# A change to a kernel

A Trainium2 kernel in raw Bass. Each change is traced through the code before it is run; then its result is given, and at the end why.

## The inputs

From the reference program:

~~~python
D_MODEL = 1024
BATCH = 1
SEQ = 512
DEPTH = 4
DEC_BATCH = 1
DEC_SEQ = 64
PAST_LEN = 256
CHUNK = 64
N_MIXERS = 3
N_SB = (DEPTH + 2) // 3
N_CONV = (DEPTH + 1) // 3
N_GLA = DEPTH // 3
SB_HEADS = 16
SB_HEAD_DIM = D_MODEL // SB_HEADS
SB_Q_BLOCK = 128
CONV_WIDTH = 3
GLA_HEADS = 4
GLA_KEY_DIM = D_MODEL // 2
GLA_VALUE_DIM = D_MODEL
GLA_DK = GLA_KEY_DIM // GLA_HEADS
GLA_DV = GLA_VALUE_DIM // GLA_HEADS
GLA_GATE_RANK = 16
GLA_GATE_NORMALIZER = 16.0
GLA_IN_DIM = 2 * GLA_KEY_DIM + 2 * GLA_VALUE_DIM + GLA_GATE_RANK
MLP_HIDDEN = 4 * D_MODEL
NORM_EPS = 1e-6
kernel_name = 'hybrid_stickbreak_shortconv_gla_stream_step'
_drawn_inputs = setup_inputs
def setup_inputs(seed: int = 0) -> dict:
    key = jax.random.key(seed)
    ks = jax.random.split(key, 24)
    f32 = jnp.float32
    def nrm(k, shape, scale=1.0):
        return jax.random.normal(k, shape, f32) * scale
    def w(k, shape, fan_in):
        return jax.random.normal(k, shape, f32) * (fan_in ** -0.5)
    def gain(k, shape):
        return 1.0 + 0.1 * jax.random.normal(k, shape, f32)
    return {
        'x_prompt': nrm(ks[0], (BATCH, SEQ, D_MODEL)),
        'x_sample': nrm(ks[1], (DEC_BATCH, DEC_SEQ, D_MODEL)),
        'cache_sb_k': nrm(ks[2], (N_SB, DEC_BATCH, PAST_LEN, SB_HEADS, SB_HEAD_DIM)),
        'cache_sb_v': nrm(ks[3], (N_SB, DEC_BATCH, PAST_LEN, SB_HEADS, SB_HEAD_DIM)),
        'state_conv': nrm(ks[4], (N_CONV, DEC_BATCH, CONV_WIDTH - 1, D_MODEL)),
        'state_gla': nrm(ks[5], (N_GLA, DEC_BATCH, GLA_HEADS, GLA_DK, GLA_DV), 0.5),
        'norm_mix': gain(ks[6], (DEPTH, D_MODEL)),
        'norm_mlp': gain(ks[7], (DEPTH, D_MODEL)),
        'sb_w_qkv': w(ks[8], (N_SB, D_MODEL, 3 * D_MODEL), D_MODEL),
        'sb_w_o': w(ks[9], (N_SB, D_MODEL, D_MODEL), D_MODEL),
        'conv_w_in': w(ks[10], (N_CONV, D_MODEL, 3 * D_MODEL), D_MODEL),
        'conv_w': w(ks[11], (N_CONV, CONV_WIDTH, D_MODEL), CONV_WIDTH),
        'conv_w_out': w(ks[12], (N_CONV, D_MODEL, D_MODEL), D_MODEL),
        'gla_w_in': w(ks[13], (N_GLA, D_MODEL, GLA_IN_DIM), D_MODEL),
        'gla_w_gk2': w(ks[14], (N_GLA, GLA_GATE_RANK, GLA_KEY_DIM), GLA_GATE_RANK),
        'gla_b_gk': nrm(ks[15], (N_GLA, GLA_KEY_DIM), 0.1),
        'gla_norm': gain(ks[16], (N_GLA, GLA_DV)),
        'gla_w_o': w(ks[17], (N_GLA, GLA_VALUE_DIM, D_MODEL), GLA_VALUE_DIM),
        'mlp_w_up': w(ks[18], (DEPTH, D_MODEL, MLP_HIDDEN), D_MODEL),
        'mlp_w_down': w(ks[19], (DEPTH, MLP_HIDDEN, D_MODEL), MLP_HIDDEN),
        'norm_final': gain(ks[20], (D_MODEL,)),
    }
def setup_inputs(seed=0):
    import zlib
    import numpy as np
    out = dict(_drawn_inputs(seed))
    spreads = {}
    factors = {}
    for name, (base, spread) in spreads.items():
        noise = np.random.default_rng([zlib.crc32(name.encode()), seed]).standard_normal(out[name].shape)
        drawn = base * np.exp(spread * noise) if base else spread * noise
        out[name] = __import__('jax').numpy.asarray(drawn.astype(out[name].dtype))
    for name, factor in factors.items():
        out[name] = (out[name] * factor).astype(out[name].dtype)
    return out
~~~

## The kernel

This version passes the check below. Parts that the changes do not touch are left out, as marked.

~~~python
from contextlib import ExitStack
import concourse.bass as bass
from concourse import mybir
F32 = mybir.dt.float32
F32R = mybir.dt.float32r
BF16 = mybir.dt.bfloat16
U8 = mybir.dt.uint8
ALU = mybir.AluOpType
ACT = mybir.ActivationFunctionType
P = 128
EPS = 1e-6
CLAMP = 2.0 ** 62
MASKED = -1e30
TRI = 8.0
D = 1024
KC = D // P
TP = 512
TS = 64
T = TP + TS
HALF = T // 2
NT = 5
SLAB = 256
HEADS = 16
HD = 64
# ... lines 25 to 30 left out
V_MIX, V_MLP, V_FIN, V_CONV, V_BG, V_GN, V_STATE, V_ROWS = 0, 32, 64, 72, 96, 100, 102, 118
# ... lines 32 to 38 left out
GH = 4
GDK, GDV = 128, 256
GT = GH * T
# ... lines 42 to 47 left out
def trunk(nc, x_prompt, x_sample, cache_sb_k, cache_sb_v, state_conv, state_gla, norm_mix, norm_mlp, sb_w_qkv, sb_w_o,
          conv_w_in, conv_w, conv_w_out, gla_w_in, gla_w_gk2, gla_b_gk, gla_norm, gla_w_o, mlp_w_up, mlp_w_down,
          norm_final, y_prompt, y_sample, sb_k_p, sb_v_p, sb_k_s, sb_v_s, conv_p, conv_s, gla_p, gla_s):
    with ExitStack() as ctx:
        def sb(name, shape, dt):
            return ctx.enter_context(nc.sbuf_tensor(name, shape, dt))
        def sem(name):
            return ctx.enter_context(nc.semaphore(name))
# ... lines 56 to 58 left out
        X = sb("X", [P, KC, T], F32)
# ... lines 60 to 63 left out
        ident = sb("ident", [P, P], F32)
        identb = sb("identb", [P, P], BF16)
        negones = sb("negones", [P, P], F32)
        tri = sb("tri", [P, P], F32)
        sums = sb("sums", [P, 2, P], F32R)
# ... lines 69 to 72 left out
        rank_raw = sb("rank_raw", [P, KC, 16], F32)
        dec = sb("dec", [P, GH, NT], F32)
        rt, rt_m, rt_l = (sb(n, [P, NT], F32) for n in ("rt", "rt_m", "rt_l"))
        e2 = sb("e2", [P, 2 * 580], F32)
        conv_y = sb("conv_y", [P, 578], F32)
# ... lines 78 to 83 left out
        mixs = passing("mixs", [P, 9216], F32)
        ahi = sb("ahi", [P, KC, T], F32R)
        alo = sb("alo", [P, KC, T], F32R)
        stg = passing("stg", [P, 9216], F32)
        rankw = passing("rankw", [P, 2, KC, P], F32R)
        hhi = sb("hhi", [P, KC, T], F32R)
        hlo = sb("hlo", [P, KC, T], F32R)
        duo = [ctx.enter_context(nc.psum_tensor(f"bank{i}", [P, D], F32)) for i in range(4)]
        bank = [duo[i // 2][:, 512 * (i % 2):512 * (i % 2) + 512] for i in range(8)]
# ... lines 93 to 97 left out
        slab_in = [sem("slab_in0"), sem("slab_in1")]
        w_hi = sem("w_hi")
        w_lo = sem("w_lo")
        chunk_done = sem("chunk_done")
        acc_free = sem("acc_free")
        sq_ready, ssq_add, xg_hi, xg_ready = sem("sq_ready"), sem("ssq_add"), sem("xg_hi"), sem("xg_ready")
        norm_sum, norm_v, norm_a = sem("norm_sum"), sem("norm_v"), sem("norm_a")
        hid_sq, hid_hi, hid_ready = sem("hid_sq"), sem("hid_hi"), sem("hid_ready")
        mix_hi, mix_ready = sem("mix_hi"), sem("mix_ready")
        x_in = [sem(f"x_in{i}") for i in range(NT)]
        vec_in, const_ready, pool_step = sem("vec_in"), sem("const_ready"), sem("pool_step")
        ident_ready, x_squared = sem("ident_ready"), sem("x_squared")
        tp_ready, ev_v, ev_a = sem("tp_ready"), sem("ev_v"), sem("ev_a")
        ck_in, cv_in = sem("ck_in"), sem("cv_in")
        z_ready, e_ready, l_ready, sp_ready = (sem(n) for n in ("z_ready", "e_ready", "l_ready", "sp_ready"))
        sp_hi, sp_lo, r_ready, a_ready, av_done = (sem(n) for n in ("sp_hi", "sp_lo", "r_ready", "a_ready", "av_done"))
        sbt_ready, sbt_v, sbt_a = sem("sbt_ready"), sem("sbt_v"), sem("sbt_a")
        u_ready, y_ready, g_ready, conv_pre = sem("u_ready"), sem("y_ready"), sem("g_ready"), sem("conv_pre")
        rank_in, wgk_in, gs_in = sem("rank_in"), sem("wgk_in"), sem("gs_in")
        rank_hi, rank_lo, rank_mm, gkl_ready, gk_mm, reset_ready = (sem(n) for n in
                                                                    ("rank_hi", "rank_lo", "rank_mm", "gkl_ready",
                                                                     "gk_mm", "reset_ready"))
        gate_n, gate_e, gate_c, gate_l, gate_m, gate_sum = (sem(n) for n in ("gate_n", "gate_e", "gate_c", "gate_l",
                                                                             "gate_m", "gate_sum"))
        og_e, og_c, og_l, og_m, og_s, og_g = (sem(n) for n in ("og_e", "og_c", "og_l", "og_m", "og_s", "og_g"))
        vt_tp, vt_v, vt_a = sem("vt_tp"), sem("vt_v"), sem("vt_a")
        kd_diff, kq_exp, qi_ready, kd_ready = (sem(n) for n in ("kd_diff", "kq_exp", "qi_ready",
# ... lines 125 to 132 stand in the diff
        y_ev, y_tp, y_raw, y_v, y_a, y_stored = (sem(n) for n in ("y_ev", "y_tp", "y_raw", "y_v", "y_a", "y_stored"))
        def cols(w):
            return w.rearrange("(k p) c -> p k c", p=P)
        mix_in = [cols(sb_w_qkv[0]), cols(conv_w_in[0]), cols(gla_w_in[0]), cols(sb_w_qkv[1])]
        mix_out = [cols(sb_w_o[0]), cols(conv_w_out[0]), cols(gla_w_o[0]), cols(sb_w_o[1])]
        def slabs(eng, count, body, peeled=0):
            for s in range(peeled):
# ... lines 140 to 144 left out
        CK = stg[:, 7168:9216].rearrange("p (j f) -> p j f", j=2)
        VT = mixs[:, 0:5120].rearrange("p (t f) -> p t f", t=NT)
        CV = mixs[:, 5120:7168].rearrange("p (j f) -> p j f", j=2)
        CKT = mixs[:, 7168:9216].rearrange("p (c k) -> p c k", c=KC)
        KT = flat(0, 8)[:, 0:4 * D].rearrange("p (t f) -> p t f", t=4)
        scr = flat(16, 24)
        def weighted(u):
            e = stg[:, (u + 1) * D:(u + 2) * D] if u < 3 else e2[:, 0:D] if u % 5 == 4 else scr[:, u % 5 * D:(u % 5 + 1) * D]
            return e.rearrange("p (e c) -> p e c", e=2)
        def parts(u):
            if u == UNITS - 1:
                both = split_q[:, 4 * T:8 * T]
            elif u % 4 == 3:
                both = split_r[:, 2 * D:4 * D]
            elif u % 4 == 2:
                both = hlo[:, :, :].rearrange("p c t -> p (c t)")[:, 2560:4608] if u < 12 else split_q[:, 0:4 * T]
            else:
                hi, lo = (w[:, 1].rearrange("p k c -> p (k c)")[:, u % 4 * D:(u % 4 + 1) * D] for w in (whi, wlo))
                return [v.rearrange("p (e c) -> p e c", e=2) for v in (hi, lo)]
            return [both[:, i * D:(i + 1) * D].rearrange("p (e c) -> p e c", e=2) for i in range(2)]
# ... lines 165 to 169 left out
        U = [e2[:, 580 * i:580 * i + 580] for i in range(2)]
        prompt, sample = slice(0, TP), slice(TP, T)
        def heads(t):
            return t.rearrange("p (h t) -> p h t", h=GH)
        def states(t):
            return t.rearrange("p (h e) -> p h e", h=GH)
        SS, SP_ = states(mixs[:, 5120:6144]), [states(mixs[:, 6144 + D * i:7168 + D * i]) for i in range(2)]
        Cs = stg[:, 0:GT]
        att = stg[:, GT:GT + 2048].rearrange("p (h t) -> p h t", h=GH)
# ... lines 179 to 191 stand in the diff
            if s == 4:
                return [(m, h) for h in range(GH + 1)]
            return [(s - 3, h) for h in ((0, 1), (2, 3, 4))[m] if h < GH or LEVELS[s - 3] != 64] if 5 <= s <= 10 else []
        def group(li, h):
            return 5 * li + h
        LEVEL_GROUPS = 5 * len(LEVELS) - 1
        G = big[:, 16:24, :]
# ... lines 199 to 201 left out
        def prompt_halves(t, h):
            v = t[:, h * T:h * T + TP].rearrange("p (b s) -> p b s", s=P)
            return v[:, :, 0:P // 2], v[:, :, P // 2:P]
        def peel(count, norm, last):
            return count if last or norm == 4 else 2 if norm is not None else 0
# ... lines 207 to 213 left out
        def _(sp):
            for t in range(NT):
                src = x_prompt[0, t * P:(t + 1) * P, :] if t < 4 else x_sample[0]
                n = P if t < 4 else TS
                sp.dma_start(flat(0, 9)[0:n, t * D:(t + 1) * D], src).then_inc(x_in[t], 16)
# ... lines 219 to 242 left out
            for t in range(NT):
                dst, n = (y_prompt[0, t * P:(t + 1) * P, :], P) if t < 4 else (y_sample[0], TS)
# ... lines 245 to 251 left out
        def _(pe):
# ... lines 253 to 431 left out
            def linear_hooks(s, m):
# ... lines 433 to 455 left out
                elif s >= 4:
                    for li, h in level_groups(s, m):
# ... lines 458 to 461 left out
                        elif li and h == 0:
                            pe.wait_ge(lv_q, li)
                            pe.wait_ge(lv_k, li)
# ... lines 465 to 468 left out
                        for i in range(4):
# ... lines 470 to 474 left out
                            mm = pe.matmul(b[0:P if h < GH else TS, i * w:(i + 1) * w], ks[:, at_:at_ + (P if h < GH else TS)],
                                           q, start=True, stop=True)
                        mm.then_inc(gl_mm, 1)
            def linear_attention(layer):
                base = first_slab(layer)
                def reuse(n):
                    if n >= 8:
                        pe.wait_ge(vt_a if n % 2 else vt_v, (n - 8) // 2 + 1)
                    return bank[(4 + n) % 8]
                pe.wait_ge(gl_cp, LEVEL_GROUPS)
                for n in range(10):
# ... lines 486 to 489 left out
                    for c in range(4):
                        mm = pe.transpose(b[0:w, c * P:(c + 1) * P], big[:, 8 + 4 * g + c, t * P:t * P + w], ident[:])
                    mm.then_inc(vt_tp, 1)
                pe.wait_ge(kd_ready, 1)
                for t in range(NT):
                    w, b = P if t < 4 else TS, reuse(10 + t)
# ... lines 496 to 543 stand in the diff
                return pe.transpose(bk[0:w, i:i + P], big[:, c, t * P:t * P + w], ident[:])
            def y_transposes(s, m):
                if (s, m) == (2, 0):
                    pe.wait_ge(y_ev, 4)
                    for t in range(4):
                        for c in range(4):
                            mm = y_chunk(t, c, bank[4 + t])
# ... lines 551 to 562 left out
            def tails_out_(s, m):
                if (s, m) == (0, 0):
                    pe.wait_ge(tails_ready, KC)
                    pe.transpose(bank[4][0:4 * KC, 0:P], tails[:].rearrange("p j i c -> p (j i c)"), ident[:]).then_inc(tails_tp, 1)
# ... lines 567 to 591 left out
            pe.wait_ge(ssq_add, 9 * 8 + KC)
            row_sums(ssq, True)
            pe.wait_ge(sq_ready, 8 * 8 + KC)
# ... lines 595 to 599 left out
        def _(act):
# ... lines 601 to 644 left out
            def token_squares(t):
                n = P if t < 4 else TS
                act.wait_ge(x_in[t], 16)
                act.activation(stg[0:n, 0:D], flat(0, 9)[0:n, t * D:(t + 1) * D], ACT.Square,
                               accum_out=x_sq[0:n, t:t + 1]).then_inc(x_squared, 1)
# ... lines 650 to 670 left out
            def keys_out(sb_index):
                def between(s, m):
                    for n in KEYS_AT[2 * s + m]:
                        if n % 2:
                            t, g = n // 2, n % 2
                            w = P if t < 4 else TS
                            dst = KT[:, t, g * 512:(g + 1) * 512] if t < 4 else e2[0:TS, g * 512:(g + 1) * 512]
# ... lines 678 to 727 left out
            def convolution(s, m):
                if s % 3 == 2:
                    c = 2 * (s // 3) + m
                    act.wait_ge(g_ready, c + 1)
                    act.activation(hhi[:, c, :], big[:, c, :], ACT.Copy).then_inc(mix_hi, 1)
            def decays(li):
                act.wait_ge(lv_l, li)
                act.wait_ge(lv_r, li)
# ... lines 736 to 738 left out
                act.activation(d, d, ACT.Exp, scale=1 / 16).then_inc(lv_e, 1)
            def linear_hooks(s, m):
                def gate_exp(r):
                    act.wait_ge(gate_n, r + 1)
                    act.activation(dt3[:, 2 * r:2 * r + 2, :], Cs3[:, 2 * r:2 * r + 2, :], ACT.Exp).then_inc(gate_e, 1)
                def gate_ln(r):
                    act.wait_ge(gate_c, r + 1)
                    d = dt3[:, 2 * r:2 * r + 2, :]
                    act.activation(d, d, ACT.Ln, bias=1.0).then_inc(gate_l, 1)
# ... lines 748 to 755 left out
                if s == 10 and m == 0:
                    act.wait_ge(gl_mm, group(7, 0))
                    act.activation(LV[0], Cs, ACT.Exp, scale=-1 / 16).then_inc(kq_exp, 1)
                    ends = Cs3[:, :, 0:TP].rearrange("p h (t s) -> p h t s", t=4)[:, :, :, P - 1]
                    act.activation(dec[:, :, 0:4], ends, ACT.Exp, scale=-1 / 16).then_inc(kq_exp, 1)
                    act.activation(dec[:, :, 4:5], Cs3[:, :, T - 1:T], ACT.Exp, scale=-1 / 16).then_inc(kq_exp, 1)
                if s == 11 and m == 0:
                    act.wait_ge(kd_diff, 1)
                    act.activation(LV[1], LV[1], ACT.Exp, scale=1 / 16).then_inc(kq_exp, 1)
                if 6 <= s <= 9 and m == 0:
                    r = s - 6
                    act.wait_ge(og_m, r + 1)
                    act.activation(sig[r % 2], sig[r % 2], ACT.Exp, scale=-1.0).then_inc(og_s, 1)
                if 5 <= s <= 8:
                    r = s - 5
                    if m == 0:
                        if r >= 2:
                            act.wait_ge(og_g, 2 * (r - 1))
                        act.wait_ge(acc_free, 2 * (first_slab(2) + s) + 4)
                        act.activation(sig[r % 2], G[:, 2 * r:2 * r + 2, :], ACT.Exp, scale=-1.0).then_inc(og_e, 1)
                    else:
                        act.wait_ge(og_c, r + 1)
                        act.activation(sig[r % 2], sig[r % 2], ACT.Ln, bias=1.0).then_inc(og_l, 1)
# ... lines 779 to 816 stand in the diff
                    w = P if t < 4 else TS
                    act.wait_ge(y_tp, t + 1)
                    act.activation(VT[0:w, t, 0:512], bank[4 + t % 4][0:w, :], ACT.Copy).then_inc(y_raw, 1)
            for layer in range(4):
                base = first_slab(layer)
                run(base, IN_SLABS, nothing, norm=2 * layer,
                    between=convolution if layer == 1 else linear_hooks if layer == 2 else None)
# ... lines 824 to 827 left out
                def residual(b, i, gain):
                    def epilogue(s, m):
                        act.wait_ge(ssq_add, 9 * i + 2 * s + m + 1)
                        act.wait_ge(acc_free, 2 * (b + s) + m + 5)
                        if gain is not None:
# ... lines 833 to 835 left out
                def hidden(b, g):
                    def epilogue(s, m):
                        act.wait_ge(acc_free, 2 * (b + s) + m + 5)
                        c = 2 * s + m
                        act.activation(sq_h[m], relu_t[m], ACT.Square).then_inc(hid_sq, 1)
                        act.activation(at(hhi, c), relu_t[m], ACT.Square).then_inc(hid_hi, 1)
# ... lines 842 to 856 left out
            act.activation(rt_l[:], rt_m[:], ACT.Ln).then_inc(norm_a, 1)
            act.wait_ge(norm_a, 2 * 8 + 1)
            act.activation(rt[:], rt_l[:], ACT.Exp, scale=-0.5).then_inc(norm_a, 1)
            act.wait_ge(norm_v, 5 * 8 + 5)
            for t in range(NT):
                w, bk = (P, bank[4 + t]) if t < 4 else (TS, bank[0])
                act.wait_ge(y_tp, NT + t + 1)
                act.activation(VT[0:w, t, 512:1024], bk[0:w, :], ACT.Copy, scale=rt[0:w, t:t + 1]).then_inc(y_a, 1)
        @block.vector
        def _(dve):
            dve.sem_inc(w_lo, 2)
            dve.sem_inc(acc_free, 4)
            def split(n, u):
                dve.wait_ge(w_hi, n + 1)
                dve.tensor_tensor(wlo[:, u], raw[:, u], whi[:, u].bitcast(F32), ALU.subtract).then_inc(w_lo, 1)
# ... lines 872 to 900 left out
            def inverse_root(i):
                dve.wait_ge(norm_sum, i + 1)
                for h in range(2):
                    ins = dve.tensor_scalar(ms[:, h * HALF:(h + 1) * HALF], bank[6 + h][:, 0:HALF], -1 / (TRI * D), EPS,
# ... lines 905 to 918 left out
            def project_out(layer):
                def epilogue(s, u, m):
                    if layer == 1 and isinstance(s, int) and (s, m) == (0, 0):
                        dve.wait_ge(kv_stored, 16 * 4)
                    for h in range(2):
                        hs = slice(h * HALF, (h + 1) * HALF)
                        dst, acc = part(big, in_chunk(layer, s, m), hs), bank[2 * m + h][:, 0:HALF]
                        if layer in (0, 3) and 2 * s + m < 8:
                            ins = dve.scalar_tensor_tensor(dst, acc, HD ** -0.5, rstd[:, hs], ALU.mult, ALU.mult)
                        elif layer == 2 and 2 * s + m < GH:
                            ins = dve.scalar_tensor_tensor(dst, acc, float(GDK) ** -0.5, rstd[:, hs], ALU.mult, ALU.mult)
                        else:
                            ins = dve.tensor_tensor(dst, acc, rstd[:, hs], ALU.mult)
# ... lines 932 to 940 left out
            def keys_out(sb_index):
                def between(s, m):
                    for n in KEYS_AT[2 * s + m]:
                        if n % 2 == 0:
                            t, g = n // 2, n % 2
                            w = P if t < 4 else TS
                            dst = KT[:, t, g * 512:(g + 1) * 512] if t < 4 else e2[0:TS, g * 512:(g + 1) * 512]
# ... lines 948 to 1011 left out
            def lo_part(layer, c, src):
                dve.wait_ge(mix_hi, 8 * layer + c + 1)
                dve.tensor_tensor(hlo[:, c, :], src, hhi[:, c, :].bitcast(F32), ALU.subtract).then_inc(mix_ready, 1)
            def right_exponents(li):
# ... lines 1016 to 1018 left out
                if half == 64:
                    for h in range(GH):
                        (cl, cr), (_, dr) = prompt_halves(Cs, h), prompt_halves(d, h)
                        ins = dve.tensor_tensor(dr, cl[:, :, 63:64].to_broadcast([P, 4, 64]), cr, ALU.subtract)
                else:
                    (cl, cr), (_, dr) = halves(Cs, half), halves(d, half)
                    mid = cl[:, :, half - 1:half].to_broadcast([P, GT // (2 * half), half])
                    ins = dve.tensor_tensor(dr, mid, cr, ALU.subtract)
                ins.then_inc(lv_r, 1)
            def decayed_queries(li):
                half, d = LEVELS[li], LV[li % 2]
                dve.wait_ge(lv_e, li)
                if half == 64:
                    for h in range(GH):
                        dr, qr = prompt_halves(d, h)[1], prompt_halves(Q, h)[1]
                        ins = dve.tensor_tensor(dr, qr, dr, ALU.mult)
                else:
                    dr, qr = halves(d, half)[1], halves(Q, half)[1]
                    ins = dve.tensor_tensor(dr, qr, dr, ALU.mult)
                ins.then_inc(lv_q, 1)
            def merge_group(li, h):
                half, n = LEVELS[li], group(li, h)
                rows, w = (P, P) if h < GH else (TS, TS)
                a, b = att[:, h, :] if h < GH else ats[:, :, :].rearrange("p h t -> p (h t)"), bank[4 + n % 4]
                dve.wait_ge(gl_mm, n + 1)
                if half == 0:
                    m = ident[0:rows, 0:w].unsqueeze(1).to_broadcast([rows, 4, w])
                    dve.tensor_tensor(a.rearrange("p (t s) -> p t s", t=4), b[0:rows, 0:4 * w].rearrange("p (t s) -> p t s", t=4),
                                      m, ALU.mult).then_inc(gl_cp, 1)
                else:
                    a = a.rearrange("p (t b s) -> p t b s", t=4, s=2 * half)[:, :, :, half:2 * half]
                    src = b[0:rows, 0:2 * w].rearrange("p (t b s) -> p t b s", t=4, s=half)
                    m = lmask[0:rows, li, 0:w // 2].rearrange("p (b s) -> p b s", s=half).unsqueeze(1)
                    dve.wait_ge(gl_cp, n)
                    dve.copy_predicated(a, m.to_broadcast([rows, 4, w // (2 * half), half]), src).then_inc(gl_cp, 1)
            def linear_hooks(s, m):
# ... lines 1055 to 1058 left out
                def gate_scan(r):
# ... lines 1060 to 1065 left out
                    for c in (2 * r, 2 * r + 1):
                        dve.tensor_tensor_scan(Cs3[:, c, :], reset, dt3[:, c, :], 0.0, ALU.mult,
                                               ALU.add).then_inc(gate_sum, 1)
                if (s, m) == (0, 1):
                    dve.wait_ge(rank_hi, 1)
                    dve.tensor_tensor(rankw[:, 1, :, 0:16], rank_raw[:], rankw[:, 0, :, 0:16].bitcast(F32),
                                      ALU.subtract).then_inc(rank_lo, 1)
                if (s, m) == (1, 1):
                    dve.wait_ge(rank_mm, 1)
                    for h in range(2):
                        hs = slice(h * HALF, (h + 1) * HALF)
                        ins = dve.tensor_tensor(gkl[:, hs], bank[6 + h][0:16, 0:HALF], rstd[0:16, hs], ALU.mult)
                    ins.then_inc(gkl_ready, 1)
                if s == 2:
                    dve.wait_ge(gk_mm, m + 1)
                    for i in range(2):
                        c = 2 * m + i
                        for h in range(2):
                            ins = dve.tensor_scalar(Cs3[:, c, h * HALF:(h + 1) * HALF], bank[4 + 2 * i + h][:, 0:HALF], -1.0,
                                                    vec[:, V_BG + c:V_BG + c + 1], ALU.mult, ALU.subtract)
                    ins.then_inc(gate_n, 1)
                if (s, m) in ((2, 1), (3, 0)):
                    gate_clamp(s - 2)
                if s == 3:
                    gate_scan(m)
# ... lines 1091 to 1105 stand in the diff
                    for i in range(2):
                        c = 2 * r + i
                        dve.scalar_tensor_tensor(G[:, c, :], G[:, c, :], vec[:, V_GN + c % 2:V_GN + c % 2 + 1],
                                                 sig[r % 2][:, i, :], ALU.mult, ALU.mult).then_inc(og_g, 1)
                if 5 <= s <= 8:
                    r = s - 5
                    if m == 0:
                        dve.wait_ge(og_e, r + 1)
                        dve.tensor_scalar(sig[r % 2], sig[r % 2], CLAMP, None, ALU.min).then_inc(og_c, 1)
                    else:
                        dve.wait_ge(og_l, r + 1)
                        dve.scalar_tensor_tensor(sig[r % 2], G[:, 2 * r:2 * r + 2, :], -1.0, sig[r % 2], ALU.mult,
                                                 ALU.max).then_inc(og_m, 1)
                if (s, m) == (10, 1):
                    dve.wait_ge(kq_exp, 1)
                    dve.wait_ge(lv_q, 7)
                    dve.tensor_tensor(Q, Q, LV[0], ALU.mult).then_inc(qi_ready, 1)
                if (s, m) == (11, 0):
                    dve.wait_ge(kq_exp, 4)
                    dve.wait_ge(lv_k, 7)
                    dve.tensor_tensor(K, K, LV[1], ALU.mult).then_inc(kd_ready, 1)
# ... lines 1127 to 1139 stand in the diff
                        dve.wait_ge(o_mm, t)
                    if t:
                        dve.wait_ge(s_new, 4 * t)
                    for h in range(GH):
                        src = bank[4 + h // 2][:, (h % 2) * GDV:(h % 2 + 1) * GDV]
                        if t == 0:
                            dve.tensor_copy(SP_[0][:, h, :], src).then_inc(s_new, 1)
                        else:
# ... lines 1148 to 1180 stand in the diff
                    dve.tensor_copy(tails_t[:], bank[4][0:4 * KC, 0:P]).then_inc(tails_out, 1)
            for layer in range(4):
                base = first_slab(layer)
                run(base, IN_SLABS, project_out(layer), norm=2 * layer,
                    between=convolution if layer == 1 else linear_hooks if layer == 2 else None, unrolled=layer in (0, 3))
                if layer in (0, 3):
                    stick_breaking(layer, layer // 3)
                elif layer == 2:
                    linear_attention(layer)
                def residual(b, i, gain):
                    def epilogue(s, u, m):
# ... lines 1192 to 1194 left out
                        for h in range(2):
                            hs = slice(h * HALF, (h + 1) * HALF)
                            ins = dve.tensor_tensor(part(X, j, hs), bank[2 * m + h][:, 0:HALF], part(X, j, hs),
                                                    ALU.add)
                        ins.then_inc(acc_free, 1)
# ... lines 1200 to 1203 left out
                        elif gain is not None:
                            normed(i, j, gain)
                    return epilogue
                def hidden(b, g):
                    def epilogue(s, u, m):
                        c = 2 * s + m
                        n = 8 * (GROUPS * layer + g)
                        for h in range(2):
                            hs = slice(h * HALF, (h + 1) * HALF)
                            ins = dve.scalar_tensor_tensor(relu_t[m][:, hs], bank[2 * m + h][:, 0:HALF], 0.0, rstd[:, hs],
                                                           ALU.max, ALU.mult)
                        ins.then_inc(acc_free, 1)
                        dve.wait_ge(hid_hi, n + c + 1)
                        dve.tensor_tensor(at(hlo, c), sq_h[m], at(hhi, c).bitcast(F32),
                                          ALU.subtract).then_inc(hid_ready, 1)
# ... lines 1219 to 1233 left out
            dve.tensor_scalar(rt_m[0:TS, 4:5], bank[1][0:TS, 4:5], -1 / (TRI * D), EPS, ALU.mult,
                              ALU.add).then_inc(norm_v, 1)
# ... lines 1236 to 1244 left out
        def _(pool):
# ... lines 1246 to 1320 left out
            def convolution(layer):
                state = vec[:, V_STATE:V_STATE + 16].rearrange("p (i c) -> p c i", i=2)
# ... lines 1323 to 1339 left out
            def tails_stored():
                pool.wait_ge(tails_out, 1)
                for i in range(2):
                    for j, dst in ((0, conv_p), (1, conv_s)):
                        row = (2 * j + i) * KC
                        pool.dma_start(dst[0, 0, i].rearrange("(c p) -> c p", p=P), tails_t[row:row + KC, :]).then_inc(stored, 16)
            def linear_attention(layer):
                base = first_slab(layer)
                def left_exponents(li):
                    half, d = LEVELS[li], LV[li % 2]
                    if li >= 3:
                        pool.wait_ge(gl_mm, group(li - 1, 0))
                    if half == 64:
                        for h in range(GH):
                            (cl, _), (dl, _) = prompt_halves(Cs, h), prompt_halves(d, h)
                            ins = pool.tensor_tensor(dl, cl, cl[:, :, 63:64].to_broadcast([P, 4, 64]), ALU.subtract)
                    else:
                        (cl, _), (dl, _) = halves(Cs, half), halves(d, half)
                        mid = cl[:, :, half - 1:half].to_broadcast([P, GT // (2 * half), half])
                        ins = pool.tensor_tensor(dl, cl, mid, ALU.subtract)
                    ins.then_inc(lv_l, 1)
                def decayed_keys(li):
                    half, d = LEVELS[li], LV[li % 2]
                    pool.wait_ge(lv_e, li)
                    if half == 64:
                        for h in range(GH):
                            dl, kl = prompt_halves(d, h)[0], prompt_halves(K, h)[0]
                            ins = pool.tensor_tensor(dl, kl, dl, ALU.mult)
                    else:
                        dl, kl = halves(d, half)[0], halves(K, half)[0]
                        ins = pool.tensor_tensor(dl, kl, dl, ALU.mult)
                    ins.then_inc(lv_k, 1)
                pool.wait_ge(gate_sum, GH)
                left_exponents(1)
                pool.wait_ge(acc_free, 2 * (base + 4) + 4)
                for li in range(1, len(LEVELS)):
                    decayed_keys(li)
                    if li + 1 < len(LEVELS):
                        left_exponents(li + 1)
                pool.wait_ge(gl_mm, LEVEL_GROUPS)
                for h in range(GH):
                    c4, k4 = (t[:, h * T:h * T + TP].rearrange("p (t s) -> p t s", s=P) for t in (Cs, LV[1]))
                    pool.tensor_tensor(k4, c4, c4[:, :, P - 1:P].to_broadcast([P, 4, P]), ALU.subtract)
                    ins = pool.tensor_tensor(LV[1][:, h * T + TP:(h + 1) * T], Cs3[:, h, TP:T],
                                             Cs3[:, h, T - 1:T].to_broadcast([P, TS]), ALU.subtract)
# ... lines 1385 to 1399 stand in the diff
                elif layer == 1:
                    convolution(layer)
                else:
                    linear_attention(layer)
                b = first_slab(layer) + IN_SLABS
                pool.wait_ge(chunk_done, 2 * b + 4)
# ... lines 1406 to 1415 left out
                if layer == 1:
                    made(pool.memset(rankw[:, :, :, :].bitcast(F32), 0.0))
                    pool.wait_ge(rank_in, 16)
                    pool.tensor_copy(rankw[:, 0, :, 0:16], rank_raw[:]).then_inc(rank_hi, 1)
                    pool.dma_start(wgk, gla_w_gk2[0]).then_inc(wgk_in, 16)
                    made(pool.memset(reset, 1.0))
                    pool.memset(reset[:, 0:T:P], 0.0).then_inc(reset_ready, 1)
# ... lines 1423 to 1442 left out
    for i, shape in enumerate(OUTPUTS):
# ... lines 1444 to 1447 left out
~~~

## The check

Each version is built for the chip and then run in the instruction-level simulator with its race detector on. The run must end, and the outputs must be finite and agree with the reference within bounds. A version can fail by a data race, a semaphore race, a deadlock, NaN or inf, wrong values, a read of memory that it has not written, or a refusal by the build. The simulator fills memory that was never written with NaN and refuses most reads of bytes that still belong to an earlier tile.

## Change 1, to the kernel above

~~~diff
--- before.py
+++ after.py
@@ -125,8 +125,9 @@
                                                                           "kd_ready"))
         gl_mm, gl_cp = sem("gl_mm"), sem("gl_cp")
         lv_l, lv_r, lv_e, lv_q, lv_k = sem("lv_l"), sem("lv_r"), sem("lv_e"), sem("lv_q"), sem("lv_k")
-        o_mm, o_out, s_mm, s_new, gsum = sem("o_mm"), sem("o_out"), sem("s_mm"), sem("s_new"), sem("gsum")
-        gn_v, gn_a = sem("gn_v"), sem("gn_a")
+        o_mm, s_mm, s_new = sem("o_mm"), sem("s_mm"), sem("s_new")
+        o_sq, o_ms, o_ln, o_rs, o_sc, ot_mm, o_gated, o_hi = (sem(n) for n in ("o_sq", "o_ms", "o_ln", "o_rs", "o_sc", "ot_mm",
+                                                                              "o_gated", "o_hi"))
         stored = sem("stored")
         tails_ready, tails_tp, tails_out = sem("tails_ready"), sem("tails_tp"), sem("tails_out")
         kv_stored = sem("kv_stored")
@@ -179,13 +180,17 @@
         ats = stg[0:TS, GT + 2048:2 * GT].rearrange("p (h t) -> p h t", h=GH)
         LV = [stg[:, (2 + i) * GT:(3 + i) * GT] for i in range(2)]
         Cs3, dt3 = heads(Cs), heads(LV[0])
-        KD_t = stg[:, 2 * GT:2 * GT + 2560].rearrange("p (t f) -> p t f", t=NT)
+        def decayed_tile(t):
+            return heads(K)[:, :, t * P:(t + 1) * P] if t < 4 else conv_y[0:TS, 0:512].rearrange("p (h s) -> p h s", h=GH)
         early = flat(8, 12)
         reset, wgk, gkl = early[:, 0:T], early[0:16, T:T + 512], early[0:16, 1088:1088 + T]
         sig = [t.rearrange("p (c t) -> p c t", c=2) for t in (e2[:, 0:2 * T], flat(12, 14))]
         Q, K = flat(0, 4), flat(4, 8)
         O = big[:, 8:16, :]
-        GMS, RG, RL = mixs[:, 8192:8704], mixs[:, 8704:9216], conv_y[:, 0:512]
+        OT = [mixs[:, 8192:9216], e2[:, 0:D]]
+        small = rank_raw[:, :, :].rearrange("p k c -> p (k c)")
+        o_sums, o_mean, o_log, o_rstd, o_tmp = (small[:, 20 * i:20 * i + 20] for i in range(5))
+        unused = stg[:, 8192:9216]
         def tile_cols(t):
             return slice(t * P, t * P + (P if t < 4 else TS))
         def level_groups(s, m):
@@ -496,48 +501,50 @@
                     for h in range(GH):
                         mm = pe.transpose(b[0:w, h * P:(h + 1) * P], K[:, h * T + t * P:h * T + t * P + w], ident[:])
                     mm.then_inc(vt_tp, 1)
-                pe.wait_ge(vt_v, 8)
-                pe.wait_ge(vt_a, 7)
-                def group_sums(t):
-                    w, b = P if t < 4 else TS, bank[6 + t % 2]
-                    sq = e2[:, 0:8 * w].rearrange("p (c t) -> p c t", c=8)
-                    pe.wait_ge(o_out, t + 1)
-                    if t >= 2:
-                        pe.wait_ge(gn_v, 4 * (t - 2) + 1)
-                    for h in range(GH):
-                        for j in range(2):
-                            mm = pe.matmul(b[:, h * w:(h + 1) * w], negones[:], sq[:, 2 * h + j, :], start=(j == 0),
-                                           stop=(j == 1))
-                    mm.then_inc(gsum, 1)
-                for t in range(NT):
+                def added_state(t):
                     w = P if t < 4 else TS
-                    bo = bank[0:2] if t % 2 == 0 else bank[2:4]
-                    state = SS if t == 4 else SP_[(t - 1) % 2]
                     if t:
                         pe.wait_ge(s_new, 4 * t)
+                    else:
+                        pe.wait_ge(vt_v, 6)
+                        pe.wait_ge(vt_a, 5)
                     for h in range(GH):
-                        mm = pe.matmul(bank[4 + h // 2][:, (h % 2) * GDV:(h % 2 + 1) * GDV], KD_t[0:w, t, h * P:(h + 1) * P],
+                        mm = pe.matmul(bank[4 + h // 2][:, (h % 2) * GDV:(h % 2 + 1) * GDV], decayed_tile(t)[0:w, h, :],
                                        VT[0:w, t, h * GDV:(h + 1) * GDV], start=True, stop=True)
                     mm.then_inc(s_mm, 1)
+                def outputs(t):
+                    w = P if t < 4 else TS
                     if t == 0:
+                        pe.wait_ge(vt_v, 8)
+                        pe.wait_ge(vt_a, 7)
                         pe.wait_ge(qi_ready, 1)
+                    if t == 4:
                         pe.wait_ge(gs_in, 16)
                     if t >= 2:
-                        pe.wait_ge(o_out, t - 1)
+                        pe.wait_ge(o_sc, t - 1)
+                    state = SS if t == 4 else SP_[(t - 1) % 2]
                     for h in range(GH):
-                        for j in range(2):
-                            i = 2 * h + j
-                            out = bo[i // 4][:, (i % 4) * P:(i % 4) * P + P] if t < 4 else bo[0][:, i * TS:(i + 1) * TS]
-                            if t:
-                                pe.matmul(out, state[:, h, j * P:(j + 1) * P], Q[:, h * T + t * P:h * T + t * P + w],
-                                          start=True, stop=False)
-                            a = att[:, h, t * P:(t + 1) * P] if t < 4 else ats[:, h, :]
-                            mm = pe.matmul(out, VT[0:w, t, h * GDV + j * P:h * GDV + (j + 1) * P], a,
-                                           start=(t == 0), stop=True)
+                        out = bank[2 * (t % 2) + h // 2][0:w, (h % 2) * GDV:(h % 2 + 1) * GDV]
+                        if t:
+                            pe.matmul(out, Q[:, h * T + t * P:h * T + t * P + w], state[:, h, :], start=True, stop=False)
+                        mm = pe.matmul(out, att[:, h, t * P:(t + 1) * P] if t < 4 else ats[:, h, :],
+                                       VT[0:w, t, h * GDV:(h + 1) * GDV], start=(t == 0), stop=True)
                     mm.then_inc(o_mm, 1)
+                def turned(t):
+                    w = P if t < 4 else TS
+                    pe.wait_ge(o_sc, t + 1)
                     if t:
-                        group_sums(t - 1)
-                group_sums(NT - 1)
+                        pe.wait_ge(o_gated, t)
+                    for c in range(KC):
+                        mm = pe.transpose(bank[6 + c // 4][:, c % 4 * w:(c % 4 + 1) * w], OT[t % 2][0:w, c * P:(c + 1) * P],
+                                          ident[0:w, 0:w])
+                    mm.then_inc(ot_mm, 1)
+                for t in range(NT):
+                    added_state(t)
+                    outputs(t)
+                    if t:
+                        turned(t - 1)
+                turned(NT - 1)
             def y_chunk(t, c, bk):
                 w = P if t < 4 else TS
                 i = c % 4 * P
@@ -779,38 +786,53 @@
             def linear_attention(layer):
                 for n in range(1, 15, 2):
                     act.wait_ge(vt_tp, n + 1)
+                    src = bank[(4 + n) % 8]
                     if n < 10:
                         g, t = n // 5, n % 5
                         dst = VT[0:P if t < 4 else TS, t, g * 512:(g + 1) * 512]
+                        act.activation(dst, src[0:dst.shape[0], :], ACT.Copy).then_inc(vt_a, 1)
                     else:
-                        dst = KD_t[0:P, n - 10, :]
-                    act.activation(dst, bank[(4 + n) % 8][0:dst.shape[0], :], ACT.Copy).then_inc(vt_a, 1)
-                def norm(t):
+                        act.activation(decayed_tile(n - 10), src.rearrange("p (h s) -> p h s", h=GH),
+                                       ACT.Copy).then_inc(vt_a, 1)
+                def squares(t):
                     w = P if t < 4 else TS
-                    gms, rg, rl = (x[:, 0:GH * w] for x in (GMS, RG, RL))
-                    act.wait_ge(gn_v, 4 * t + 1)
-                    act.activation(rl, gms, ACT.Ln).then_inc(gn_a, 1)
-                    act.wait_ge(gn_a, 3 * t + 1)
-                    act.activation(rg, rl, ACT.Exp, scale=-0.5).then_inc(gn_a, 1)
-                    act.wait_ge(gn_a, 3 * t + 2)
-                    act.activation(rl, rg, ACT.Square).then_inc(gn_a, 1)
+                    act.wait_ge(o_mm, t + 1)
+                    for h in range(GH):
+                        ins = act.activation(unused[0:w, h * GDV:(h + 1) * GDV],
+                                             bank[2 * (t % 2) + h // 2][0:w, (h % 2) * GDV:(h % 2 + 1) * GDV], ACT.Square,
+                                             accum_out=o_sums[0:w, GH * t + h:GH * t + h + 1])
+                    ins.then_inc(o_sq, 1)
+                def root(t):
+                    w, c = P if t < 4 else TS, slice(GH * t, GH * t + GH)
+                    act.wait_ge(o_ms, t + 1)
+                    act.activation(o_log[0:w, c], o_mean[0:w, c], ACT.Ln).then_inc(o_ln, 1)
+                    act.wait_ge(o_ln, 2 * t + 1)
+                    act.activation(o_rstd[0:w, c], o_log[0:w, c], ACT.Exp, scale=-0.5).then_inc(o_ln, 1)
+                def scaled(t):
+                    w = P if t < 4 else TS
+                    act.wait_ge(o_rs, 3 * t + 3)
+                    if t >= 2:
+                        act.wait_ge(ot_mm, t - 1)
+                    for h in range(GH):
+                        ins = act.activation(OT[t % 2][0:w, h * GDV:(h + 1) * GDV],
+                                             bank[2 * (t % 2) + h // 2][0:w, (h % 2) * GDV:(h % 2 + 1) * GDV], ACT.Copy,
+                                             scale=o_rstd[0:w, GH * t + h:GH * t + h + 1])
+                    ins.then_inc(o_sc, 1)
+                def rounded(t):
+                    act.wait_ge(o_gated, t + 1)
+                    act.activation(hhi[:, 0:4, tile_cols(t)], O[:, 0:4, tile_cols(t)], ACT.Copy).then_inc(o_hi, 1)
                 for t in range(NT):
-                    w, bo = P if t < 4 else TS, bank[0:2] if t % 2 == 0 else bank[2:4]
-                    sq = e2[:, 0:8 * w].rearrange("p (c t) -> p c t", c=8)
-                    act.wait_ge(o_mm, t + 1)
-                    for dst, f in ((O[:, :, tile_cols(t)], ACT.Copy), (sq, ACT.Square)):
-                        if t and f is ACT.Square:
-                            act.wait_ge(gsum, t)
-                        n = 8 if t == 4 else 4
-                        for g in range(8 // n):
-                            ins = act.activation(dst[:, n * g:n * g + n, :], bo[g][:, :].rearrange("p (c t) -> p c t", c=n), f)
-                    ins.then_inc(o_out, 1)
+                    squares(t)
+                    root(t)
                     if t:
-                        norm(t - 1)
-                norm(NT - 1)
-                for c in range(KC):
-                    act.wait_ge(gn_v, 4 * NT)
-                    act.activation(hhi[:, c, :], O[:, c, :], ACT.Copy).then_inc(mix_hi, 1)
+                        rounded(t - 1)
+                    scaled(t)
+                for c in range(4, KC):
+                    act.activation(hhi[:, c, prompt], O[:, c, prompt], ACT.Copy)
+                rounded(NT - 1)
+                for c in range(4, KC):
+                    act.activation(hhi[:, c, sample], O[:, c, sample], ACT.Copy).then_inc(o_hi, 1)
+                act.sem_inc(mix_hi, KC)
                 act.wait_ge(stored, 16 * 6)
             def y_unscaled(s, m):
                 for t in range(4) if (s, m) == (2, 0) else (4,) if (s, m) == (2, 1) else ():
@@ -1091,15 +1113,17 @@
                     if m:
                         dve.wait_ge(gate_sum, GH)
                         right_exponents(1)
-                if (s, m) == (4, 0):
-                    decayed_queries(1)
+                        for li, h in level_groups(4, 0):
+                            merge_group(li, h)
+                        decayed_queries(1)
                 if 4 <= s <= 9:
                     if m == 0:
                         right_exponents(s - 2)
                     else:
                         decayed_queries(s - 2)
-                for li, h in level_groups(s, m):
-                    merge_group(li, h)
+                if (s, m) != (4, 0):
+                    for li, h in level_groups(s, m):
+                        merge_group(li, h)
                 if 6 <= s <= 9 and m == 0:
                     r = s - 6
                     dve.wait_ge(og_s, r + 1)
@@ -1127,13 +1151,14 @@
             def linear_attention(layer):
                 for n in range(0, 15, 2):
                     dve.wait_ge(vt_tp, n + 1)
+                    src = bank[(4 + n) % 8]
                     if n < 10:
                         g, t = n // 5, n % 5
                         dst = VT[0:P if t < 4 else TS, t, g * 512:(g + 1) * 512]
+                        dve.tensor_copy(dst, src[0:dst.shape[0], :]).then_inc(vt_v, 1)
                     else:
-                        t = n - 10
-                        dst = KD_t[0:P if t < 4 else TS, t, :]
-                    dve.tensor_copy(dst, bank[(4 + n) % 8][0:dst.shape[0], :]).then_inc(vt_v, 1)
+                        dst = decayed_tile(n - 10)
+                        dve.tensor_copy(dst, src[0:dst.shape[0], :].rearrange("p (h s) -> p h s", h=GH)).then_inc(vt_v, 1)
                 def new_state(t):
                     dve.wait_ge(s_mm, t + 1)
                     if t >= 2:
@@ -1148,33 +1173,51 @@
                             old = SS if t == 4 else SP_[(t - 1) % 2]
                             dve.scalar_tensor_tensor(SP_[t % 2][:, h, :], old[:, h, :], dec[:, h, t:t + 1], src, ALU.mult,
                                                      ALU.add).then_inc(s_new, 1)
-                def sums(t):
-                    w = P if t < 4 else TS
-                    dve.wait_ge(gsum, t + 1)
-                    dve.tensor_scalar(GMS[:, 0:GH * w], bank[6 + t % 2][:, 0:GH * w], -1 / (TRI * GDV), EPS, ALU.mult,
-                                      ALU.add).then_inc(gn_v, 1)
-                def normed_tile(t):
-                    w = P if t < 4 else TS
-                    gms, rg, rl = (x[:, 0:GH * w] for x in (GMS, RG, RL))
-                    dve.wait_ge(gn_a, 3 * t + 3)
-                    dve.scalar_tensor_tensor(rl, rl, -0.5, gms, ALU.mult, ALU.mult).then_inc(gn_v, 1)
-                    dve.wait_ge(gn_v, 4 * t + 2)
-                    dve.scalar_tensor_tensor(rg, rl, 1.5, rg, ALU.add, ALU.mult).then_inc(gn_v, 1)
-                    dve.wait_ge(gn_v, 4 * t + 3)
-                    dve.wait_ge(g_ready, KC + t + 1)
-                    o = O[:, :, tile_cols(t)].rearrange("p (h j) t -> p h j t", j=2)
-                    dve.tensor_tensor(o, o, rg.rearrange("p (h t) -> p h t", h=GH).unsqueeze(2).to_broadcast([P, GH, 2, w]),
-                                      ALU.mult).then_inc(gn_v, 1)
+                def mean(t):
+                    w, c = P if t < 4 else TS, slice(GH * t, GH * t + GH)
+                    dve.wait_ge(o_sq, t + 1)
+                    dve.tensor_scalar(o_mean[0:w, c], o_sums[0:w, c], 1 / GDV, EPS, ALU.mult, ALU.add).then_inc(o_ms, 1)
+                def root(t):
+                    w, c = P if t < 4 else TS, slice(GH * t, GH * t + GH)
+                    y, tmp = o_rstd[0:w, c], o_tmp[0:w, c]
+                    dve.wait_ge(o_ln, 2 * t + 2)
+                    dve.tensor_tensor(tmp, y, y, ALU.mult).then_inc(o_rs, 1)
+                    dve.wait_ge(o_rs, 3 * t + 1)
+                    dve.scalar_tensor_tensor(tmp, tmp, -0.5, o_mean[0:w, c], ALU.mult, ALU.mult).then_inc(o_rs, 1)
+                    dve.wait_ge(o_rs, 3 * t + 2)
+                    dve.scalar_tensor_tensor(y, tmp, 1.5, y, ALU.add, ALU.mult).then_inc(o_rs, 1)
+                def gated(t):
+                    w, c = P if t < 4 else TS, tile_cols(t)
+                    dve.wait_ge(ot_mm, t + 1)
+                    for g in range(2):
+                        ins = dve.tensor_tensor(O[:, 4 * g:4 * g + 4, c], bank[6 + g][:, 0:4 * w].rearrange("p (c t) -> p c t", c=4),
+                                                G[:, 4 * g:4 * g + 4, c], ALU.mult)
+                    ins.then_inc(o_gated, 1)
+                def low(t):
+                    dve.wait_ge(o_hi, t + 1)
+                    for c in range(4) if t == 4 else (slice(0, 4),):
+                        ins = dve.tensor_tensor(hlo[:, c, tile_cols(t)], O[:, c, tile_cols(t)],
+                                                hhi[:, c, tile_cols(t)].bitcast(F32), ALU.subtract)
+                        if t == 4:
+                            ins.then_inc(mix_ready, 1)
                 dve.wait_ge(kq_exp, 3)
+                dve.wait_ge(og_g, KC)
                 new_state(0)
                 new_state(1)
                 for t in range(NT):
-                    sums(t)
+                    if t:
+                        gated(t - 1)
+                    mean(t)
                     if t + 2 < NT:
                         new_state(t + 2)
-                    normed_tile(t)
-                for c in range(KC):
-                    lo_part(layer, c, O[:, c, :])
+                    root(t)
+                    if t:
+                        low(t - 1)
+                gated(NT - 1)
+                low(NT - 1)
+                for c in range(4, KC):
+                    dve.wait_ge(o_hi, NT + c - 3)
+                    dve.tensor_tensor(hlo[:, c, :], O[:, c, :], hhi[:, c, :].bitcast(F32), ALU.subtract).then_inc(mix_ready, 1)
             def tails_rows(s, m):
                 if (s, m) == (0, 0):
                     dve.wait_ge(tails_tp, 1)
@@ -1385,15 +1428,9 @@
                 ins.then_inc(kd_diff, 1)
                 pool.wait_ge(chunk_done, 2 * (base + IN_SLABS) + 3)
                 pool.dma_start(SS, state_gla[0, 0].rearrange("h k e -> k h e")).then_inc(gs_in, 16)
-                pool.wait_ge(og_g, KC)
-                for t in range(NT):
-                    o = O[:, :, tile_cols(t)]
-                    pool.wait_ge(o_out, t + 1)
-                    pool.tensor_tensor(o, o, G[:, :, tile_cols(t)], ALU.mult).then_inc(g_ready, 1)
-                    if t >= 3:
-                        pool.wait_ge(s_new, 4 * (t + 1))
-                        pool.dma_start((gla_p if t == 3 else gla_s)[0, 0].rearrange("h k e -> k h e"),
-                                       SP_[t % 2][:, :, :]).then_inc(stored, 16)
+                for t, dst in ((3, gla_p), (4, gla_s)):
+                    pool.wait_ge(s_new, 4 * (t + 1))
+                    pool.dma_start(dst[0, 0].rearrange("h k e -> k h e"), SP_[t % 2][:, :, :]).then_inc(stored, 16)
             for layer in range(4):
                 if layer in (0, 3):
                     stick_breaking(layer, layer // 3)
~~~

### Trace

1. Hunks in order.
   - Semaphores: o_out, gsum, gn_v and gn_a go; o_sq, o_ms, o_ln, o_rs, o_sc, ot_mm, o_gated and o_hi come.
   - Buffers: KD_t goes. `decayed_tile` places tiles 0-3 inside K and tile 4 in conv_y. OT sits in mixs 8192:9216 and e2 0:1024. `small` is 5x20 columns of rank_raw, and `unused` is stg 8192:9216.
   - PE: `added_state`, `outputs` (token-major, banks 0-3) and `turned` (banks 6-7). The gs_in wait moves from t=0 to t=4.
   - ACT: `squares`, `root`, `scaled`, `rounded`, then a bare `sem_inc(mix_hi, KC)`.
   - DVE hooks: the merges of (4,0) and decayed_queries(1) move to (3,1).
   - DVE linear_attention: new copies into `decayed_tile`, then `mean`, `root`, `gated`, `low`.
   - Pool: the G multiplication goes; only the two state stores stay.

2. Do the new buffers collide? T=576 and GT=2304, so LV[1] is stg 6912:9216 and `unused` lies in it. LV[1] is last read by `dve.tensor_tensor(K, K, LV[1], ALU.mult).then_inc(kd_ready, 1)`. PE waits kd_ready before the K transposes, and ACT writes `unused` only after o_mm, so the chain closes. `small` uses 100 of rank_raw's 128 columns. rank_raw's DVE reader increments rank_lo in the (0,1) hook, long before, and DVE's own later work precedes o_sums through s_new and o_mm. OT[1] overlaps sig[0], whose last readers increment og_g. DVE waits `og_g, KC` before any o_rs, and `scaled(1)` needs o_rs 6.

3. Is K overwritten too early in place? Tile t is written only after `act.wait_ge(vt_tp, n + 1)` (or the DVE twin), that is, after all four head transposes of the same columns. Other tiles use other columns. Shapes are [128,4,128] for t<4 and [64,4,128] for tile 4. The transposes land in banks 6, 7, 0, 1, 2 for n=10..14.

4. PE start. `added_state(0)` waits vt_v 6 (n=0..10 even) and vt_a 5 (n=1..9 odd), so VT and tile 0 are ready and banks 4-5 are drained. `outputs(0)` waits vt_v 8 and vt_a 7, so banks 0-3 and 6-7 are drained too. In `outputs` each head's group finishes before the next head's `start=True` in that bank. By the Trainium skill's PSUM page, first_mm clears bits and not data, so the finished head keeps its values.

5. The engines' loops, run by hand from t=0.
   - PE: `added_state(0)` gives s_mm 1; `outputs(0)` gives o_mm 1. At t=1, `added_state(1)` waits s_new 4 and gives s_mm 2; `outputs(1)` gives o_mm 2. Then `turned(0)` runs `pe.wait_ge(o_sc, t + 1)`, which is o_sc >= 1. Only afterwards does t=2 run `added_state(2)`, which gives s_mm 3.
   - ACT: `squares(0)` waits o_mm 1 and gives o_sq 1. `root(0)` waits o_ms 1 and gives o_ln 2. `scaled(0)` runs `act.wait_ge(o_rs, 3 * t + 3)`, which is o_rs >= 3, before o_sc becomes 1.
   - DVE: `new_state(0)` (s_mm 1) and `new_state(1)` (s_mm 2, s_new 4) bring s_new to 8. In the loop at t=0, `gated` is skipped and `mean(0)` gives o_ms 1. Then `if t + 2 < NT: new_state(t + 2)` calls `new_state(2)`, whose first line `dve.wait_ge(s_mm, t + 1)` is s_mm >= 3. `root(0)`, the only source of o_rs 1..3, stands after it.

6. Does anything break that circle? s_mm 3 needs PE past `turned(0)`. That needs o_sc 1 from `scaled(0)`, which needs o_rs 3 from DVE `root(0)`, which is queued behind the wait for s_mm 3. s_mm's printed increments are only one per `added_state`, o_sc's only `scaled`, and o_rs's only DVE `root`. No printed `sem_inc` preloads them: DVE's opening ones cover w_lo and acc_free. A wait on an engine's stream holds what follows it in that stream. The cycle is therefore PE -> ACT -> DVE -> PE, with s_mm stuck at 2, o_rs at 0 and o_sc at 0. The old code had PE's `group_sums(0)` wait only on o_out, which ACT produced without DVE's norm, so new_state(2) ahead of normed_tile(0) was harmless there.

7. Remaining places. gs_in is now awaited only in `outputs(4)`, which follows `added_state(4)`. `new_state(4)` reads SS after s_mm 5, o_mm 4 and s_new 16, none of which follows gs_in. The old wait at t=0 reached DVE through o_mm, so SS's DMA write and DVE's read are now unordered in the printed lines. That is a data race, but it stands at t=4, behind the stuck point.

8. The moved merges at (3,1) wait gl_mm from PE's hook (4,0). Whether PE reaches that hook without DVE leaving (3,1) depends on the left-out slab loops; it is left open, and it could only produce an earlier hang.

9. The tail of linear_attention: o_hi counts 5 from `rounded` and 4 from the sample copies. `o_hi, NT + c - 3` asks for 6..9, and mix_ready gets 4+4. The counts agree. The bare mix_hi increment is no completion signal, but hhi's readers in DVE wait o_hi; whether PE waits mix_hi directly is in left-out lines.

10. Weighing: the circle of step 6 holds on every schedule and is met in the first trip. The SS race of step 7 comes later and is never reached. The run is expected to stop with PE in `turned(0)`, ACT in `scaled(0)` and DVE in `new_state(2)`.

Verdict before the run: it deadlocks (chance of passing: 3 in 100).

### Result

The version deadlocked.

~~~text
DeadlockException: Deadlock detected!
simulate(): machine quiescent with 52 timeline(s) still parked — deadlock:
  core 0 I-18473: parked on SemWait { wait: SyncWait { sync_type: semaphore, id: 190, ant_name: Some("o_rs"), wait_mode: sem_ge_imm, wait_value: Some(3), wait_reg: None }, receive_overhead_ns: 8 }
  core 0 I-22805: parked on SemWait { wait: SyncWait { sync_type: semaphore, id: 185, ant_name: Some("s_mm"), wait_mode: sem_ge_imm, wait_value: Some(3), wait_reg: None }, receive_overhead_ns: 11 }
  core 0 I-25330: parked on SemWait { wait: SyncWait { sync_type: semaphore, id: 186, ant_name: Some("s_new"), wait_mode: sem_ge_imm, wait_value: Some(16), wait_reg: None }, receive_overhead_ns: 8 }
  core 0 I-25490: parked on SemWait { wait: SyncWait { sync_type: semaphore, id: 103, ant_name: Some("w_lo"), wait_mode: sem_ge_reg, wait_value: None, wait_reg: Some("SP_tmp_741") }, receive_overhead_ns: 0 }
[cut]
~~~

## Trying a fix

Steps 5 and 6 found this circle. I-18473 is ACT's `scaled(0)` parked on o_rs >= 3, and I-22805 is DVE's `new_state(2)` parked on s_mm >= 3. The repair must issue DVE's `root(t)` first. Step 7's SS race needs a gs_in wait before DVE's read. The message is cut.

~~~diff
--- before.py
+++ after.py
@@ -1164,4 +1164,6 @@
                     if t >= 2:
                         dve.wait_ge(o_mm, t)
+                    if t == 4:
+                        dve.wait_ge(gs_in, 16)
                     if t:
                         dve.wait_ge(s_new, 4 * t)
@@ -1209,7 +1211,7 @@
                         gated(t - 1)
                     mean(t)
+                    root(t)
                     if t + 2 < NT:
                         new_state(t + 2)
-                    root(t)
                     if t:
                         low(t - 1)
~~~

`root(t)` raises o_rs to 3t+3, so `scaled(t)`, `turned(t)` and `added_state(t + 2)` can follow before `new_state(t + 2)` waits for s_mm t+3; `gated(t - 1)` already stands ahead. The added gs_in wait orders the state DMA before DVE's read of SS, and Pool issues that DMA without needing later DVE work. The bare increment of mix_hi could still expose a race if left-out PE lines rely on it, which remains the main risk. Chance of passing: 80 in 100.

The patched version passed the check.

The pass shows that both hunks together satisfy the check; neither was run alone, so the gs_in wait is not proven separately, and the patched version was not run on a chip. The patch cures the ring: `root(t)` now comes first. It gives up issuing `new_state(t + 2)` ahead of `root(t)`, but keeps two states in advance. Moving PE's `turned(t - 1)` behind `added_state(t + 1)` would also break the ring, not run, so the forecast's "must" was too strong. The forecast's mix_hi worry guessed at left-out lines.

## Why change 1 failed

The rule comes from the code: each stream passes its waits in order, so a look-ahead call may not stand before the work that its own wait depends on. Before the change, PE's `group_sums(0)` asked ACT for o_out alone, and from t=2 on `group_sums(t)` also asked DVE for `sums(t - 2)`, which DVE issues before `new_state(t)`. So DVE's early state calls were harmless. A chip would be harmed too (not run): the Trainium skill's page on debugging hangs names unsatisfiable semaphore waits as a cause.

The trace in hindsight. The forecast before the first run was right, and steps 5 and 6 decided it. Recounted, one detail is wrong for tile 0: step 2 orders o_sums through s_new, but `outputs(0)` follows no s_new wait. There the order from DVE runs through vt_v 8 and o_mm 1, so step 2's conclusion stands. Step 8 rested on left-out slab loops; the result settles it, since ACT and DVE parked past the moved merges. Step 9's doubt about PE and mix_hi also lay in left-out lines; the first run stopped before it mattered, and the patched version passed with the bare increment in place. Step 7's second fault, `new_state(4)` reading SS with no order after gs_in, holds by the printed lines but was never run by itself. The patched version orders that read with DVE's own wait, while PE keeps its wait for its own read in `outputs(4)`.

To carry over. When a change makes one engine's pipeline wait, directly or through a third engine, on a result that another engine computes, recheck every look-ahead call on that other engine: run the trips by hand from the first and see whether the work it waits for is queued behind the result it delays.
